# Four-layer transformer trunk with three attention mixers and feed-forward blocks

A Trainium2 kernel in Tile, and a series of changes to it. Each change is traced through the code, then its result is given.

The kernel runs four layers over 256 tokens, held as two 128-row tiles, each layer being one of three attention mixers followed by a feed-forward block. Weights stream through `next_unit`: a DMA on `nc.sync` fills one of four `raw` slots, ScalarE writes the rounded part `hi`, and VectorE or GPSIMD writes the remainder `lo`, so that TensorE can form near-fp32 products from two or three matmuls. In mixers B and C, `pairs` walks eight head pairs: `attend_s` computes scores and exponentials for round `r`, `attend_pv` applies the values for round `r - 1`, and the output projection's units are fetched and used along the way. Tile pools with fixed slot counts per tag hold the SBUF and PSUM buffers, and data dependencies order the engines. `issue_after` and `later` add extra order, holding weight splits behind chosen exponentials.

## The inputs

The reference program's inputs, by name, type and shape:

~~~text
x: float32 [1, 256, 1024]
rel_table: float32 [32, 16]
norm_gains: float32 [4, 4, 1024]
a_w_in: float32 [2, 1024, 9216]
a_w_o: float32 [2, 1024, 1024]
b_w_in: float32 [1, 1024, 1280]
b_sinks: float32 [1, 16]
b_w_o: float32 [1, 1024, 1024]
c_w_in: float32 [1, 1024, 1840]
c_cmp_pos: float32 [1, 2, 32, 64]
c_cmp_w1: float32 [1, 2, 2048, 256]
c_cmp_w2: float32 [1, 2, 256, 64]
c_w_o: float32 [1, 1024, 1024]
ffn_w_up: float32 [4, 1024, 5632]
ffn_conv_w: float32 [4, 3, 5632]
ffn_conv_b: float32 [4, 5632]
ffn_w_down: float32 [4, 2816, 1024]
~~~

## The kernel

This version passes the check below. Parts that the changes do not touch are left out, as marked.

~~~python
import math
from contextlib import ExitStack
import numpy as np
import concourse.bass as bass
import concourse.tile as tile
from concourse import mybir
from concourse.masks import make_identity
F32 = mybir.dt.float32
F32R = mybir.dt.float32r
BF16 = mybir.dt.bfloat16
AF = mybir.ActivationFunctionType
ALU = mybir.AluOpType
AX = mybir.AxisListType
PSUM = bass.MemoryType.PSUM
DRAM = bass.MemoryType.DRAM
P = 128
D = 1024
KB = D // P
S = 256
H = 16
HD = 64
NPAIR = H // 2
DEPTH = 4
N_MIXERS = 3
D_FF = 2816
NFF = D_FF // P
NUM_BUCKETS = 32
MAX_DISTANCE = 2048
EPS = 1e-6
BIG = 1e30
DILATIONS = ((128, 1), (512, 4), (2048, 16))
ROW_B, ROW_C, NROW = 1024, 1408, 1792
SCALE = 0.125
UNIT = 1024
U = 1
EVERY = 1
HOLD = 8
AHEAD = 8
ACT_LAG = 3
RAW = 4
ROWS = [slice(0, 64), slice(64, P)]
TILES = [slice(0, P), slice(P, S)]
TURNS = [slice(0, S, 2), slice(1, S, 2)]
WBUFS = 6
TUNED = {'DUPM': 'pool', 'EVC2': '0', 'EVC3': '0', 'CS': 'gg', 'CM': '13', 'BM': '13', 'FREE': '0', 'EVB1': '0', 'EVB4': '0', 'EVC1': '0', 'EVC4': '0', 'EVF': '0', 'BS': 'gv', 'AS': 'vv', 'AEV': '3', 'TAIL': '2', 'CH1': '1', 'CR4': '0', 'CR6': '0', 'BR4': '0', 'BR6': '1', 'XF': '5', 'XA': '4', 'XB': '4', 'XC': '2', 'PFH': '1', 'WARM': '0', 'RG': 'V', 'ORD': '1', 'E1': '3', 'G1': '1', 'X1': '1', 'GATE': 'G', 'CH0': '0', 'CW0': '9', 'CW1': '9', 'PB': '6', 'PTB': '3', 'VHB': '0', 'VHC': '0', 'BPO': '4', 'CPO': '4', 'BLAG': '1', 'CLAG': '1', 'FDB': 'v', 'FDC': 'v', 'FD': 'v', 'FDL': 'v', 'QB': '5', 'VB': '3', 'PA': '6', 'BA': '2', 'AO': '0', 'AQ': '3', 'AV': '0'}
XF = int(TUNED.get("XF", "3"))
XA = int(TUNED.get("XA", "3"))
XB = int(TUNED.get("XB", "3"))
XC = int(TUNED.get("XC", "2"))
def EV(x):
    return int(TUNED.get("EV" + x, "0" if x == "F" else "1"))
BB = int(TUNED.get("BB", "4"))
FREE = int(TUNED.get("FREE", "1"))
TAIL = int(TUNED.get("TAIL", "2"))
ORD = int(TUNED.get("ORD", "1"))
GATE = TUNED.get("GATE", "D")
PB = int(TUNED.get("PB", "8"))
PTB = int(TUNED.get("PTB", "2"))
VB = int(TUNED.get("VB", "3"))
QBUFS = int(TUNED.get("QB", "6"))
def opt(name, default):
    return TUNED.get(name, default)
MIXER = [i % N_MIXERS for i in range(DEPTH)]
def unit_cols(w, cols):
    return w[:, cols].reshape(KB, P, -1).transpose(1, 0, 2).reshape(P, -1)
def tok_units(w):
    n = w.shape[1]
    k = UNIT // n
    blocks = w.reshape(KB, P, n).transpose(1, 0, 2)
    return [blocks[:, i : i + k].reshape(P, -1) for i in range(0, KB, k)]
def a_units(w_in, w_o):
    HQ = H * HD
    out = []
    def qk(hp):
        for g in range(3):
            for i in range(2):
                c0 = (g * 3 + i) * HQ + hp * P
                out.append(unit_cols(w_in, slice(c0, c0 + P)))
    def v(hp, groups):
        for g in groups:
            c0 = (g * 3 + 2) * HQ + hp * P
            both = w_in[:, c0 : c0 + 2 * P].reshape(KB, P, 2 * P).transpose(1, 0, 2)
            for half in range(2):
                out.append(both[:, 4 * half : 4 * half + 4].reshape(P, -1))
# ... lines 85 to 93 left out
def pair_cols(r):
    return np.concatenate([np.arange(r * HD, (r + 1) * HD), np.arange((8 + r) * HD, (9 + r) * HD)])
def b_units(w_in, w_o):
    HQ = H * HD
# ... lines 98 to 102 left out
def c_units(w_in, w1, w_o):
    HQ = H * HD
# ... lines 105 to 144 left out
def pack_conv(conv_w, conv_b):
    both = np.concatenate([conv_w, conv_b[:, None]], 1)
    return both.reshape(DEPTH, 4, 2, NFF, P).transpose(0, 4, 3, 2, 1).reshape(DEPTH, P, NFF * 8)
# ... lines 148 to 155 left out
def shape_constants():
# ... lines 157 to 176 left out
    return onehot, np.concatenate([mask_c, any_c, slot], 1).copy()
def halves(first, end):
    cut = max(first, end - 2)
    return [(k, h) for k in range(first, cut) for h in range(2)] + [(k, h) for h in range(2) for k in range(cut, end)]
class Trunk:
    def __init__(self, ctx, tc, ins, out, layers):
        self.tc, self.nc, self.ctx, self.ins, self.out, self.layers = tc, tc.nc, ctx, ins, out, layers
        nc = self.nc
        def pool(name, bufs=1, space=None):
            kw = {} if space is None else {"space": space}
            return ctx.enter_context(tc.tile_pool(name=name, bufs=bufs, **kw))
        self.const = pool("const")
        self.work = pool("work")
        self.small = pool("small", 6)
        self.wpool = pool("weights")
        self.dram = pool("scratch", 1, DRAM)
        self.psum = pool("psum", 1, PSUM)
        self.unit = 0
        self.behind = []
        self.marks = []
        self.bounds = {}
        self.att_layer = None
        self.pool_every = 0
        self.vhi = 0
    def ps_mm(self, name):
        return self.psum.tile([P, 512], F32, tag="mm", bufs=2, name=name)
    def ps_one(self, name):
        return self.psum2.tile([P, 512], F32, tag="one", bufs=2, name=name)
    def ps_big(self, name):
        return self.psum2.tile([P, 2, 512], F32, tag="big", bufs=1, name=name)
    def ps_tr(self, name):
        return self.psum.tile([P, 512], F32, tag="tr", bufs=2, name=name)
    def ps_ot(self, name):
        return self.psum.tile([P, 512], F32, tag="ot", bufs=2, name=name)
    def ps_y(self, t, name):
        if t == 1 and self.two_banks:
            y = self.ps_big(f"y1_{name}")
            return [y[:, i] for i in range(2)]
        return [(self.ps_mm, self.ps_one)[t](f"y{t}_{i}_{name}") for i in range(2)]
    def split(self, hi, lo, src, engine=None, vh=False):
        if vh:
            self.nc.vector.tensor_copy(hi, src)
        else:
            self.nc.scalar.activation(hi, src, AF.Copy)
        (engine or self.nc.vector).tensor_tensor(lo, src, hi.bitcast(F32), op=ALU.subtract)
    def load(self, c):
        raw = self.wpool.tile([P, U * UNIT], F32, tag="raw", bufs=RAW, name=f"raw{c}")
        self.nc.sync.dma_start(raw, self.ins["weights"][c])
        return raw
    def next_unit(self, pool=None):
        nc = self.nc
        u = self.unit
        if u in self.at_unit:
            self.at_unit.pop(u)()
        self.unit += 1
        c, j = divmod(u, U)
        self.behind = [x for x in self.behind if u < x[0] + x[2]]
        self.bounds[u] = [ins for first, others, _ in self.behind if u >= first for ins in others]
        with ExitStack() as ctx:
            for ins in self.bounds.pop(u - RAW, ()):
                ctx.enter_context(self.tc.issue_after(ins))
            if j == 0:
                self.raw = self.ahead.pop(0) if self.ahead else self.load(c)
        pool, bufs = pool or (self.wpool, WBUFS)
        hi = pool.tile([P, UNIT], F32R, tag="wh", bufs=bufs, name=f"wh{u}")
        lo = pool.tile([P, UNIT], F32R, tag="wl", bufs=bufs, name=f"wl{u}")
        with ExitStack() as ctx:
            for ins in self.bounds[u]:
                ctx.enter_context(self.tc.issue_after(ins))
            gp = self.pool_every and u % self.pool_every == 0
            vh = self.vhi and u % self.vhi == 0
            self.split(hi, lo, self.raw[:, j * UNIT : (j + 1) * UNIT], nc.gpsimd if gp else None, vh)
        return hi, lo
    def mm3(self, out, lhs, rhs, start, stop):
        lh, ll = lhs
        rh, rl = rhs
        mm = self.nc.tensor.matmul
        mm(out, lh, rh, start=start, stop=False)
        mm(out, lh, rl, start=False, stop=False)
        return mm(out, ll, rh, start=False, stop=stop)
    def setup(self):
        nc, ins = self.nc, self.ins
        self.h = [self.const.tile([P, D], F32, name=f"h{t}") for t in range(2)]
        for i in range(2):
            half = slice(i * 512, (i + 1) * 512)
            nc.sync.dma_start(self.h[0][:, half], ins["x"][:P, half])
        self.att_begin(self.layers[0])
        place = (self.att, "v", VB) if MIXER[self.layers[0]] == 0 else (self.att, "gain", 2)
        gain = self.gain(self.layers[0], 0, place, nc.sync)
        self.ahead = [self.load(0), self.load(1)]
        if int(TUNED.get("X1", "1")):
            self.ahead += [self.load(2), self.load(3)]
            nc.sync.dma_start(self.h[1], ins["x"][P:])
        else:
            nc.sync.dma_start(self.h[1], ins["x"][P:])
            self.ahead += [self.load(2), self.load(3)]
        self.ident = self.const.tile([P, P], F32, name="ident")
        make_identity(nc, self.ident)
        self.neg_half = self.const.tile([P, 1], F32, name="neg_half")
        nc.gpsimd.memset(self.neg_half, -0.5)
        return gain
    def bias_setup(self):
        nc, ins = self.nc, self.ins
        if self.rows is not None:
            return
        self.rows = self.dram.tile([H, NROW], F32, name="rows")
        with self.tc.tile_pool(name="setup", bufs=1) as sp:
            onehot = sp.tile([64, NROW], F32, name="onehot")
            nc.sync.dma_start(onehot, ins["onehot"])
            table = sp.tile([64, 32], F32, name="table")
            nc.gpsimd.memset(table, 1.0)
            nc.sync.dma_start(table[:NUM_BUCKETS, :H], ins["rel_table"])
            rows = sp.tile([H, NROW], F32, name="rows_sb")
            for i in range(4):
                n = NROW // 4
                ps = self.ps_mm(f"rows_ps{i}")
                nc.tensor.matmul(ps[:32, :n], table, onehot[:, i * n : (i + 1) * n], start=True, stop=True)
                nc.vector.tensor_copy(rows[:, i * n : (i + 1) * n], ps[:H, :n])
            nc.sync.dma_start(self.rows, rows)
    def toeplitz(self, dst, head, first, *dims):
        base = self.rows[0:1, 0:1]
        dims = dims or ([1, P], [1, dst.shape[-1]])
        src = bass.AP(base.tensor, base.offset + head * NROW + first, [list(x) for x in dims])
        self.nc.sync.dma_start(dst, src)
    def rstd(self, ms, name):
        nc = self.nc
        v = self.small.tile([P, 1], F32, tag="v", name=f"v_{name}")
        nc.vector.tensor_scalar(v, ms[:, 0:1], ms[:, 1:2], EPS, op0=ALU.add, op1=ALU.add)
        r = self.small.tile([P, 1], F32, tag="r", name=f"r_{name}")
        self.p_last = nc.gpsimd.tensor_tensor(r, v, self.neg_half, op=ALU.pow)
        return r
    def gain(self, layer, n, place, queue=None):
        pool, tag, bufs = place
        g = pool.tile([P, D], F32, tag=tag, bufs=bufs, name=f"gain{layer}_{n}")
        row = self.ins["norm_gains"][layer, n : n + 1]
        (queue or self.nc.gpsimd).dma_start(g, bass.AP(row.tensor, row.offset, [[0, P], [1, D]]))
        return g
    def square(self, ms, i, x, name):
        junk = self.work.tile([P, 512], BF16, tag="junk", bufs=1, name=f"junk_{name}_{i}")
        return self.nc.scalar.activation(junk, x, AF.Square, scale=D**-0.5, accum_out=ms[:, i : i + 1])
    def post_norm(self, t, y, g, name):
        nc = self.nc
        ms = self.small.tile([P, 2], F32, tag="ms", name=f"ms_{name}")
        z = self.work.tile([P, 2, 512], F32, tag="z", bufs=2, name=f"z_{name}")
        def gained(i):
            nc.vector.tensor_tensor(z[:, i], y[i], g[:, i * 512 : (i + 1) * 512], op=ALU.mult)
# ... lines 323 to 330 left out
    def pre_norm(self, t, g, name):
        nc = self.nc
        ms = self.small.tile([P, 2], F32, tag="ms", name=f"ms_{name}")
        for i in range(2):
            square = self.square(ms, i, self.h[t][:, i * 512 : (i + 1) * 512], name)
        z = self.work.tile([P, D], F32, tag="z", bufs=2, name=f"z_{name}")
# ... lines 337 to 356 left out
    def new_yT(self, name):
        return [self.work.tile([P, KB, S], F32R, tag=f"yT{i}", bufs=1, name=f"yT{i}_{name}") for i in range(2)]
    def proj(self, out, yT, unit):
        hi, lo = (u.rearrange("p (k n) -> p k n", k=KB) for u in unit)
        for k in range(KB):
            last = self.mm3(out, (hi[:, k], lo[:, k]), (yT[0][:, k], yT[1][:, k]), k == 0, k == KB - 1)
        return last
# ... lines 364 to 371 left out
    def early(self, yT, outs, late, more):
        nc = self.nc
        units = [self.next_unit() for _ in range(6)]
        both = [self.ps_ot(f"early{self.unit}_{t}") for t in range(2)]
        for t in range(2):
            if t == 1:
                late()
            self.proj_tok(TILES[t], both[t], yT, units[:4], 2)
            tok = self.work.tile([P, 512], F32, tag="z", bufs=2, name=f"tok{self.unit}_{t}")
            nc.scalar.activation(tok, both[t], AF.Copy)
            last = self.proj_tok(TILES[t], more[:, t * S : (t + 1) * S], yT, units[4:])
            with self.tc.issue_after(last.ins):
                for n in range(4):
                    nc.tensor.transpose(outs[n][:, t * P : (t + 1) * P], tok[:, n * P : (n + 1) * P], self.ident)
    def turn(self, more, n, after):
        nc = self.nc
        tok = self.work.tile([P, 512], F32, tag="z", bufs=2, name=f"tok{self.unit}")
        tok = tok[:, : 2 * n * P].rearrange("p (t n) -> p t n", t=2)
        nc.scalar.activation(tok, more.rearrange("p (t n) -> p t n", t=2)[:, :, : n * P], AF.Copy)
        out = self.ps_tr(f"turn{self.unit}")
        with self.tc.issue_after(after.ins):
            for t in range(2):
                for j in range(n):
                    nc.tensor.transpose(out[:, j * S + t * P : j * S + (t + 1) * P], tok[:, t, j * P : (j + 1) * P], self.ident)
        return out
    def rows_mm(self, y, xT, unit, half, start, stop):
        sl = slice(half * 512, half * 512 + 512)
        return self.mm3(y[half], xT, (unit[0][:, sl], unit[1][:, sl]), start, stop)
    @staticmethod
    def backwards(x):
        ap = [list(a) for a in x.ap]
        return bass.AP(x.tensor, x.offset + ap[-1][1] - 1, ap[:-1] + [[-1, ap[-1][1]]])
    def stats(self, n, name):
        return [self.small.tile([P, n], F32, tag=f"{w}{n}", bufs=6, name=f"{w}_{name}") for w in ("nm", "den")]
    def exps(self, p, s, bias, st, c, floor=BIG, n=None):
        nc = self.nc
        nm, den = (x[:, c : c + 1] for x in st)
        nc.vector.tensor_tensor_reduce(p if n is None else p[:, :n], s, self.backwards(bias), -SCALE, floor, ALU.add, ALU.min, nm)
        self.marks.append(nc.scalar.activation(p, p, AF.Exp, bias=nm, scale=-1.0, accum_out=den))
    def later(self, mark, n=1):
        self.behind.append((self.unit, [mark.ins], n))
    def scale(self, p, rden, c, more=None, how="v"):
        if how == "a":
            assert more is None
            self.nc.scalar.activation(p, p, AF.Copy, scale=rden[:, c : c + 1])
            return
        eng = self.nc.gpsimd if how == "g" else self.nc.vector
        if more is None:
            eng.tensor_scalar(p, p, rden[:, c : c + 1], None, op0=ALU.mult)
        else:
            eng.tensor_scalar(p, p, rden[:, c : c + 1], more, op0=ALU.mult, op1=ALU.mult)
    def p_transposed(self, parts, name):
        nc = self.nc
        ps = self.ps_tr(f"pT_{name}")
        for i, x in enumerate(parts):
            nc.tensor.transpose(ps[:, i * P : (i + 1) * P], x, self.ident)
        n = len(parts) * P
        pt = self.att.tile([P, 2, self.pt_cols], F32R, tag="pt", bufs=self.pt_bufs, name=f"pt_{name}")
        self.split(pt[:, 0, :n], pt[:, 1, :n], ps[:, :n])
        return pt
    def pv(self, out, v, parts, name, start, stop):
        mm = self.nc.tensor.matmul
        if not self.padded:
            pt = self.p_transposed(parts, name)
            mm(out, v[0], pt[:, :, :S], start=start, stop=False)
            mm(out[:, :, P:], v[1], pt[:, :, S:], start=False, stop=stop)
            return
        pt = self.padded_t(parts, name)
        for kt in range(2):
            sl = slice(0, S) if kt else slice(S, 2 * S)
            for i in range(2):
                mm(out[:, 0], v[kt], pt[i][:, sl], start=start and kt == 0 and i == 0, stop=stop and kt == 1 and i == 1)
    def padded_t(self, parts, name):
        ps = self.ps_tr(f"pT_{name}")
        for i, x in enumerate((parts[2], parts[0], parts[1])):
            self.nc.tensor.transpose(ps[:, i * P : (i + 1) * P], x, self.ident)
        pt = self.pts[self.n_pt % len(self.pts)]
        self.n_pt += 1
        self.split(pt[0][:, P:], pt[1][:, P:], ps[:, : 3 * P])
        return pt
    def fold(self, o, a, ps, name, how):
        nc = self.nc
        me, other = ROWS[a], ROWS[1 - a]
        if self.padded:
            tmp = self.att.tile([P, S], F32, tag="tmp", bufs=2, name=f"tmp_{name}")
            if how == "V":
                nc.vector.tensor_copy(tmp[me], ps[other, 0])
            else:
                nc.scalar.activation(tmp[me], ps[other, 0], AF.Copy)
            nc.vector.tensor_tensor(o, ps[me, 0], tmp[me], op=ALU.add)
            return
        tmp = self.att.tile([P, 2, S], F32, tag="tmp", bufs=int(opt("TB", "1")), name=f"tmp_{name}")
        nc.scalar.activation(tmp[me, 0], ps[other, 0], AF.Copy)
        nc.vector.tensor_tensor(tmp[me, 0], ps[me, 0], tmp[me, 0], op=ALU.add)
        if a == 0 and how == "v":
            nc.vector.tensor_tensor(o, ps[me, 1], tmp[me, 0], op=ALU.add)
        else:
            nc.scalar.activation(tmp[me, 1], ps[:HD, 1], AF.Copy)
            (nc.vector if how == "v" else nc.gpsimd).tensor_tensor(o, tmp[me, 1], tmp[me, 0], op=ALU.add)
    def att_begin(self, L):
        if L == self.att_layer:
# ... lines 473 to 478 left out
        self.att = self.att_ctx.enter_context(self.tc.tile_pool(name="att", bufs=1))
        self.oT = [self.att.tile([P, NPAIR, S], F32R, name=f"oT{i}") for i in range(2)]
        self.padded = MIXER[L] and opt("PAD" + "ABC"[MIXER[L]], "1") == "1"
        if self.padded:
            self.pts = [[self.att.tile([P, 2 * S], F32R, name=f"pt{n}_{i}") for i in range(2)] for n in range(self.pt_bufs)]
# ... lines 484 to 489 left out
    def p_tiles(self, shapes, name):
        return [self.att.tile([P, *x], F32, tag=f"p{i}", bufs=self.p_bufs, name=f"p{i}_{name}") for i, x in enumerate(shapes)]
    def o_done(self, hp, o, turned=False):
        out = [x[:, hp] for x in self.oT]
        if turned:
            out = [x.rearrange("p (m t) -> p t m", t=2) for x in out]
            o = o.rearrange("p (t m) -> p t m", t=2)
        self.split(*out, o)
    def out_proj(self, name, more, gains=False):
        pool = self.att_ctx.enter_context(self.tc.tile_pool(name="more", bufs=1))
        if gains:
            self.prefetch(pool)
        units = []
        y = [None, None]
        def fetch(n):
            while len(units) < n:
                units.append(self.next_unit((pool, more) if len(units) >= NPAIR - more else None))
        self.fetch = fetch
        def part(t, k, half):
            if y[t] is None:
                y[t] = self.ps_y(t, name)
            x = [o[:, k, t * P : (t + 1) * P] for o in self.oT]
            return self.rows_mm(y[t], x, units[k], half, k == 0, k == NPAIR - 1)
        return part, y
    def out_early(self, part, k):
        for half in range(2):
            part(0, k, half)
    def out_done(self, part, y, done, finish):
        for k in range(NPAIR - HOLD):
            for half in range(2):
# ... lines 520 to 543 left out
    def mixer_a(self, yT, L, finish, late):
# ... lines 545 to 554 left out
        def proj_v(jobs, late=None, then=None):
# ... lines 556 to 563 left out
            for i, (hp, g) in enumerate(jobs):
# ... lines 565 to 567 left out
                v = att.tile([P, 8, P], F32R, tag="v" if g else "v0", bufs=VB if g else 3, name=f"vt{L}_{hp}_{g}")
# ... lines 569 to 573 left out
        def attend_s(hp):
            for a in range(2):
                name = f"{L}_{hp}_{a}"
                head = 2 * hp + a
                ps = [att.tile([P, 4, P], F32, tag="p", bufs=self.p_bufs, name=f"p{name}_{t}") for t in range(2)]
                nm, den = self.stats(2, name)
                for t in range(2):
                    bias = att.tile([P, 4 * P], F32, tag="bias", bufs=int(opt("BA", "3")), name=f"bias{name}_{t}")
                    far = bias[:, :S].rearrange("p (g k) -> p g k", g=2)
                    self.toeplitz(far, head, 0, (1, P), (S, 2), (1, P))
                    self.toeplitz(bias[:, S:], head, 2 * S + t, (2, P), (1, S))
                    s = self.ps_big(f"s{name}_{t}").rearrange("p a (u h k) -> p (a u) h k", u=2, h=2)
                    for g in range(3):
                        x = qkt[hp, g][:, a]
                        if g:
                            self.mm_s(s[:, 1 + g], x[:, 0, TURNS[t]], x[:, 1:, TURNS[t]], True, True)
                        else:
                            for i in range(2):
                                self.mm_s(s[:, :2, 0], x[:, 0, TURNS[t]], x[:, 1 + i], i == 0, i == 1)
                    far = self.backwards(bias[:, :S])
                    nc.vector.tensor_tensor(far, s[:, 2:, 1], far, op=ALU.add)
                    p, mn = ps[t], nm[:, t : t + 1]
                    nc.vector.tensor_tensor_reduce(p, s[:, :, 0], self.backwards(bias), -SCALE, BIG, ALU.add, ALU.min, mn)
                    self.marks.append(nc.scalar.activation(p, p, AF.Exp, bias=mn, scale=-1.0, accum_out=den[:, t : t + 1]))
                nc.vector.reciprocal(den, den)
                for t in range(2):
                    self.scale(ps[t], den, t, None, opt("AS", "vv")[t])
                probs[hp, a] = ps
# ... lines 602 to 617 left out
        def out_tile(hp, a):
            return self.ps_ot(f"ot{L}_{hp}_{a}").rearrange("p (h t m) -> p h t m", h=2, t=2)
        def folded(hp, ots, how):
            o = att.tile([P, S], F32, tag="o", bufs=1, name=f"o{L}_{hp}")
            for a in range(2):
                self.fold(o[ROWS[a]], a, ots[a].rearrange("p h t m -> p h (t m)"), f"{L}_{hp}_{a}", how)
            self.o_done(hp, o, True)
        def attend_pv(hp, how):
            ots = []
            for a in range(2):
                ps = out_tile(hp, a)
                pv_near(hp, a, ps)
                pv_far(hp, a, ps)
                ots.append(ps)
            folded(hp, ots, how)
# ... lines 633 to 635 left out
        qkp = qk_ctx.enter_context(self.tc.tile_pool(name="qk", bufs=1))
        self.qks = [qkp.tile([P, 2, 3, S], F32R, name=f"qk{i}") for i in range(QBUFS)]
# ... lines 638 to 644 left out
        for hp in range(NPAIR - 2):
# ... lines 646 to 650 left out
            if hp + 1 in (2, 4):
                proj_v([(hp + 1, 1), (hp + 1, 2)])
        hp = NPAIR - 2
        attend_s(hp)
        self.pool_every = int(opt("AQ", "0"))
        proj_qk(hp + 1)
        self.pool_every = int(opt("AV", "0"))
        attend_s(hp + 1)
        ots = [out_tile(hp, a) for a in range(2)]
        def then(g):
            for a in range(2):
                if g == 0:
                    pv_near(hp, a, ots[a])
                if g == 2:
                    pv_far(hp, a, ots[a])
        proj_v([(hp, g) for g in range(3)], None, then)
        qk_ctx.close()
        self.pool_every = int(opt("AO", "0"))
        part, y = self.out_proj(f"o{L}", XA, True)
        for k in range(NPAIR):
            self.later(self.marks[-4 + k // 2])
            self.fetch(k + 1)
        folded(hp, ots, fd)
        attend_pv(hp + 1, opt("FDL", "v"))
        self.later(self.marks[-1], 4)
        for k in range(NPAIR - 1):
            with ExitStack() as ctx:
                if k >= 2:
                    ctx.enter_context(self.tc.issue_after(self.s_last.ins))
                self.out_early(part, k)
        self.pool_every = 0
        self.out_done(part, y, NPAIR - 1, finish)
    def proj_pair(self, yT, r, q, then=None):
        ps = (self.ps_tr if then else self.ps_mm)(f"q{self.unit}")
        for i in range(2):
            last = self.proj(ps[:, i * S : (i + 1) * S], yT, self.next_unit())
            if then and i == 0:
                then(last)
        self.q_done(q, r, ps)
    def q_done(self, q, r, ps):
        for a in range(2):
            me, other = ROWS[a], ROWS[1 - a]
            src = ps[me].rearrange("p (r s) -> p r s", r=2)
            self.nc.scalar.activation(q[me, r : r + 2, a], src, AF.Copy)
            self.nc.vector.tensor_tensor(q[other, r : r + 2, a], src, q[me, r : r + 2, a].bitcast(F32), op=ALU.subtract)
    def k_done(self, kd, kl, ps):
        nc = self.nc
        src = ps.rearrange("p (i s) -> p i s", s=S)
        for a in range(2):
            for half in range(2):
                nc.scalar.activation(kd[ROWS[half], :, a], src[ROWS[a]], AF.Copy)
            me = ROWS[a]
            nc.gpsimd.memset(kl[ROWS[1 - a], :, a].bitcast(F32), 0.0)
            nc.vector.tensor_tensor(kl[me, :, a], src[me], kd[me, :, a].bitcast(F32), op=ALU.subtract)
    def mm_s(self, out, q, k, start, stop):
        with ExitStack() as ctx:
            if self.s_last is not None and ORD:
                ctx.enter_context(self.tc.issue_after(self.s_last.ins))
            self.s_last = self.nc.tensor.matmul(out, q, k, start=start, stop=stop)
    def qk(self, out, q, k, kl):
        self.mm_s(out, q, k, True, False)
        self.mm_s(out, q, kl, False, True)
    def ps_s(self, one, name):
        return [(self.ps_one if one else self.ps_mm)(f"s{name}_{i}") for i in range(2)]
    def early_q(self, yT, q, late, more):
        tiles = [self.ps_mm(f"q{self.unit}_{r}") for r in range(2)]
        self.early(yT, [x[:, i * S : (i + 1) * S] for x in tiles for i in range(2)], late, more)
        for r in range(2):
            self.q_done(q, 2 * r, tiles[r])
    def pairs(self, yT, q, attend_s, attend_pv, L, finish, hook=None):
        part, y, done = None, None, 0
        self.n_out = 0
        self.marks = []
        per = 4 if MIXER[L] == 1 else 8
        for r in range(NPAIR):
            with ExitStack() as ctx:
                if r == 0:
                    for x in self.first:
                        ctx.enter_context(self.tc.issue_after(x.ins))
                attend_s(r)
            X = "BC"[MIXER[L] - 1]
            G = lambda k, d: int(TUNED.get(X + k, d))
            if r == 0:
                if MIXER[L] == 2:
                    self.pool_every = EV("C3")
            for c in range(2):
                if hook and r == G(f"H{c}", c):
                    hook[0](c)
                if hook and r == G(f"W{c}", c):
                    hook[1](c)
            if r == 0 and MIXER[L] == 2:
                self.proj_pair(yT, 4, q)
            if r == 0:
                self.proj_pair(yT, 6, q)
            if r == 1:
                self.pool_every = EV("C4" if MIXER[L] == 2 else "B4")
                self.vhi = int(TUNED.get("VH" + X, "0"))
                part, y = self.out_proj(f"o{L}", XB if MIXER[L] == 1 else XC)
            while part and self.n_out < min(NPAIR, 2 * r):
                self.later(self.marks[-1 - per])
                self.n_out += 1
                self.fetch(self.n_out)
            if r >= 1:
                attend_pv(r - 1)
            while r >= G("PO", 4) and done < r - G("LAG", 1):
                self.out_early(part, done)
                done += 1
        attend_pv(NPAIR - 1)
        self.later(self.marks[-1], 4)
        self.pool_every = self.vhi = 0
        self.out_done(part, y, done, finish)
    def mixer_b(self, yT, L, finish, late):
        nc, ins = self.nc, self.ins
        self.att_begin(L)
        att = self.att
        sink = att.tile([P, H], F32, name="sink")
        row = ins["b_sinks"][L // N_MIXERS : L // N_MIXERS + 1]
        nc.sync.dma_start(sink, bass.AP(row.tensor, row.offset, [[0, P], [1, H]]))
        nsink = att.tile([P, H], F32, name="nsink")
        nc.scalar.activation(nsink, sink, AF.Copy, scale=-1.0)
        q = att.tile([P, NPAIR, 2, S], F32R, name="q")
        more = self.ps_one(f"kv{L}")
        self.early_q(yT, q, late, more)
        self.prefetch(att)
        self.bias_setup()
        kd, kl = (att.tile([P, 1, 2, S], F32R, name=x) for x in ("kd", "kl"))
        self.proj_pair(yT, 4, q, lambda last: self.k_done(kd, kl, self.turn(more, 1, last)[:, :S]))
        v = att.tile([P, 2, 2, 2, P], F32R, name="v")
        nc.gpsimd.memset(v.bitcast(F32), 0.0)
        src = more.rearrange("p (t x g b) -> p t x g b", t=2, x=2, b=HD)[:, :, 1]
        own = [v[:, :, :, i, :HD] for i in range(2)]
        own = [bass.AP(x.tensor, x.offset, [list(x.ap[0]), list(x.ap[1]), [x.ap[2][0] + HD, 2], list(x.ap[3])]) for x in own]
        self.split(*own, src)
        probs = {}
        def attend_s(r):
            name = f"{L}_{r}"
            st = self.stats(4, name)
            ss = self.ps_s(str(r) not in TUNED.get("BM", "13"), name)
            for a in range(2):
                head = r + 8 * a
                bias = att.tile([P, 1, S], F32, tag="bias", bufs=BB, name=f"bias{name}_{a}")
                self.toeplitz(bias[:, 0], head, ROW_B)
                p = att.tile([P, P + S + 2], F32, tag="p", bufs=self.p_bufs, name=f"p{name}_{a}")
                ends = p[:, P : P + 1]
                ends = bass.AP(ends.tensor, ends.offset, [list(ends.ap[0]), [S + 1, 2]])
                own = nsink[:, head : head + 1]
                nc.gpsimd.tensor_copy(ends, bass.AP(own.tensor, own.offset, [list(own.ap[0]), [0, 2]]))
                pp = [p[:, : P + 1], p[:, P + 1 :]]
                s = ss[a].rearrange("p (t k) -> p t k", t=2)
                for t in range(2):
                    self.qk(s[:, t], q[:, r, a, TILES[t]], kd[:, 0, a], kl[:, 0, a])
                for t in range(2):
                    n = (t + 1) * P
                    self.exps(pp[t], s[:, t, :n], bias[:, 0, :n], st, 2 * a + t, own, n)
                probs[r, a] = pp
            nc.vector.reciprocal(st[1], st[1])
            for a in range(2):
                for t in range(2):
                    n = (t + 1) * P
                    sc = st[1][:, 2 * a + t : 2 * a + t + 1]
                    sc = bass.AP(sc.tensor, sc.offset, [list(sc.ap[0]), [0, n]])
                    nc.gpsimd.tensor_tensor(probs[r, a][t][:, :n], probs[r, a][t][:, :n], sc, op=ALU.mult)
        def attend_pv(r):
            o = self.ps_ot(f"ot{L}_{r}")[:, :S]
            for a in range(2):
                pp = probs.pop((r, a))
                pt = self.padded_t([pp[0][:, :P], pp[1][:, :P], pp[1][:, P:S]], f"{L}_{r}_{a}")
                for kt in range(2):
                    sl = slice(0, S) if kt else slice(S, 2 * S)
                    self.mm3(o, [v[:, kt, a, i] for i in range(2)], [x[:, sl] for x in pt], a == kt == 0, a == kt == 1)
            self.o_done(r, o)
        self.pairs(yT, q, attend_s, attend_pv, L, finish)
    def compress(self, att, ps, L, kc, vc, slot):
        nc, ins = self.nc, self.ins
        posT = att.tile([P, 2, 32], F32, name="posT")
        nc.sync.dma_start(posT, ins["cmp_pos"])
        w2 = att.tile([P, 2, 2, P], F32, name="w2")
        nc.sync.dma_start(w2, ins["cmp_w2"])
        cT = att.tile([P, 2, S + 32], F32, name="cT")
        nc.gpsimd.memset(cT[:, :, S:], 0.0)
        nc.scalar.activation(cT[:, :, :S], ps.rearrange("p (a b) -> p a b", a=2), AF.Copy)
        hid = att.tile([32, 2, 256], F32, name="hid")
        for i in range(2):
            xf = att.tile([P, 16, 2, 16], F32, tag="xf", bufs=1, name=f"xf{i}")
            for g in range(2):
                gp = slice(64 * g, 64 * g + 64)
                for jj in range(2):
                    win = cT[gp, i, jj : jj + 2 * 16].rearrange("p (m e) -> p m e", e=2)[:, :, 0:1]
                    src = bass.AP(win.tensor, win.offset, [list(win.ap[0]), [2, 16], [16, 16]])
                    pos = posT[gp, i].rearrange("p (m e) -> p m e", e=2)[:, :, jj : jj + 1]
                    pos = bass.AP(pos.tensor, pos.offset, [list(pos.ap[0]), [2, 16], [0, 16]])
                    nc.vector.tensor_tensor(xf[64 * jj : 64 * jj + 64, :, g], src, pos, op=ALU.add)
            xs = [att.tile([P, 16, 32], F32R, tag=f"xs{j}", bufs=2, name=f"xs{i}_{j}") for j in range(2)]
            self.split(xs[0], xs[1], xf.rearrange("p m g c -> p m (g c)"))
# ... lines 845 to 856 left out
        hidT = att.tile([P, 2, 32], F32, name="hidT")
        if "T" in GATE: self.first = [nc.vector.tensor_copy(hidT.rearrange("p a b -> p (a b)"), ps[:, :64]), g1]
        else: self.first = [nc.scalar.activation(hidT.rearrange("p a b -> p (a b)"), ps[:, :64], AF.Copy)]
        hidV = att.tile([P, 2, 4, 32], F32, name="hidV")
# ... lines 861 to 880 left out
        vhl = att.tile([P, P], F32R, name="vhl")
# ... lines 882 to 884 left out
    def mixer_c(self, yT, L, finish, late):
# ... lines 886 to 888 left out
        self.cst = att.tile([P, 280], F32, name="cst")
        nc.gpsimd.dma_start(self.cst, ins["masks"])
        slot = self.cst[:, 272:280]
        kc = [att.tile([P, 2, 32], F32R, name=f"kc{i}") for i in range(2)]
        for x in kc:
            nc.gpsimd.memset(x.bitcast(F32), 0.0)
        vc = att.tile([P, 8, P], F32R, name="vc")
        q = att.tile([P, NPAIR, 2, S], F32R, name="q")
# ... lines 897 to 900 left out
        v = att.tile([P, 8, P], F32R, name="v")
# ... lines 902 to 909 left out
        kd, kl = (att.tile([P, 2, 2, S], F32R, name=x) for x in ("kd", "kl"))
# ... lines 911 to 913 left out
        gT = self.work.tile([P, D], F32, tag="z", bufs=2, name="gT")[:, :S]
# ... lines 915 to 918 left out
        gate = att.tile([P, 2, 3 * H], F32, name="gate")
        nc.vector.tensor_scalar(gate, ps[:, :S].rearrange("p (t n) -> p t n", t=2)[:, :, : 3 * H], 0.5, 0.5, op0=ALU.mult, op1=ALU.add)
        self.pool_every = EV("C2")
        with self.tc.tile_pool(name="cmp", bufs=1) as cp:
            self.compress(cp, cc, L, kc, vc, slot)
        flats, pcs, probs = {}, {}, {}
        def compressed(c):
            lT = self.work.tile([P, D], F32, tag="z", bufs=2, name=f"lT{c}")[:, :S]
# ... lines 927 to 936 left out
            n = att.tile([P, 2, 8, 16], F32, tag="nc", bufs=1, name=f"nc{c}")
# ... lines 938 to 940 left out
            m = self.small.tile([P, 16], F32, tag="m16", bufs=2, name=f"mc{c}")
# ... lines 942 to 945 left out
            den = self.small.tile([P, 16], F32, tag="d16", bufs=2, name=f"dc{c}")
# ... lines 947 to 957 left out
        def weights(c):
# ... lines 959 to 962 left out
            pc = att.tile([P, 2, S], F32R, tag="pc", bufs=2, name=f"pc{c}")
            self.split(pc[:, 0], pc[:, 1], ps[:, :S])
            pcs[c] = pc
        def attend_s(r):
            for a in range(2):
                name = f"{L}_{r}_{a}"
                head = r + 8 * a
                bias = att.tile([P, 1, S], F32, tag="bias", bufs=BB, name=f"bias{name}")
                self.toeplitz(bias[:, 0], head, ROW_C)
                pp = self.p_tiles([(2, P), (2, S)], name)
                st = self.stats(4, name)
                ss = self.ps_s(a == 0 or str(r) not in TUNED.get("CM", "01234"), name)
                for t in range(2):
                    n = (t + 1) * P
                    s = ss[t][:, : 2 * n].rearrange("p (b k) -> p b k", b=2)
                    self.qk(s, q[:, r, a, TILES[t]], kd[:, :, a, :n], kl[:, :, a, :n])
                    for br in range(2):
                        self.exps(pp[t][:, br], s[:, br], bias[:, 0, :n], st, 2 * t + br)
                nc.vector.reciprocal(st[1], st[1])
                CS = TUNED.get("CS", "vv")
                if "g" in CS:
                    gsel = gate[:, :, H + head : H + head + 1]
                    gsel = bass.AP(gsel.tensor, gsel.offset, [list(gsel.ap[0]), [3 * H, 2], [H, 2]])
                    rg = self.small.tile([P, 4], F32, tag="rg", bufs=4, name=f"rg_{name}")
                    (nc.gpsimd if "G" in TUNED.get("RG", "V") else nc.vector).tensor_tensor(rg.rearrange("p (t b) -> p t b", t=2), st[1].rearrange("p (t b) -> p t b", t=2), gsel, op=ALU.mult)
                for t in range(2):
                    if CS[t] == "g":
                        n = (t + 1) * P
                        sc = rg[:, 2 * t : 2 * t + 1]
                        sc = bass.AP(sc.tensor, sc.offset, [list(sc.ap[0]), [1, 2], [0, n]])
                        nc.gpsimd.tensor_tensor(pp[t], pp[t], sc, op=ALU.mult)
                        continue
                    for br in range(2):
                        c = (br + 1) * H + head
                        self.scale(pp[t][:, br], st[1], 2 * t + br, gate[:, t, c : c + 1])
                probs[r, a] = pp
        def attend_pv(r):
            o = att.tile([P, S], F32, tag="o", bufs=1, name=f"o{L}_{r}")
            for a in range(2):
                name = f"{L}_{r}_{a}"
                pp = probs.pop((r, a))
                ps = self.ps_ot(f"ot{name}").rearrange("p (h q) -> p h q", h=2)
                n = 2 * (r % 4) + a
                for br in range(2):
                    parts = [pp[0][:, br], pp[1][:, br, :P], pp[1][:, br, P:]]
                    self.pv(ps, [v[:, 4 * k + 2 * br + a] for k in range(2)], parts, f"{name}_{br}", br == 0, False)
                if r // 4 not in pcs:
                    weights(r // 4)
                pc = pcs[r // 4]
                if self.padded:
                    for i in range(2):
                        nc.tensor.matmul(ps[:, 0], vc[:, n], pc[:, i], start=False, stop=i == 1)
                else:
                    nc.tensor.matmul(ps, vc[:, n], pc, start=False, stop=True)
                self.fold(o[ROWS[a]], a, ps, name, opt("FDC", "p"))
            self.o_done(r, o)
        self.pairs(yT, q, attend_s, attend_pv, L, finish, (compressed, weights))
    def ffn(self, yT, L, finish, late):
        nc = self.nc
        with self.tc.tile_pool(name="ffn", bufs=1) as fp:
            cw = fp.tile([P, NFF, 2, 4], F32, name="cw")
            nc.sync.dma_start(cw, self.ins["conv"][L])
            act = [fp.tile([P, NFF, S], F32R, name=f"act{i}") for i in range(2)]
            def activate(i, ps):
                c = fp.tile([P, 2, S], F32, tag="c", bufs=2, name=f"c{L}_{i}")
# ... lines 1028 to 1036 left out
                g = fp.tile([P, S], F32, tag="g", bufs=2, name=f"g{L}_{i}")
# ... lines 1038 to 1056 left out
            y = [self.ps_y(t, f"ff{L}") for t in range(2)]
            def part(t, k, unit, half):
                x = [a[:, k, t * P : (t + 1) * P] for a in act]
                return self.rows_mm(y[t], x, unit, half, k == 0, k == NFF - 1)
# ... lines 1061 to 1075 left out
    def run(self):
# ... lines 1077 to 1095 left out
        for n, L in enumerate(self.layers):
            for sub in range(2):
                yT, zs, was = state["yT"], z, name
                def late():
                    self.transpose_in(1, zs[1], yT, f"{was}_1")
                def prefetch(pool):
                    place = (pool, "gain", 2)
                    gains[L, 1 + 2 * sub] = self.gain(L, 1 + 2 * sub, place)
                    if nxt:
                        gains[nxt] = self.gain(*nxt, place)
# ... lines 1106 to 1119 left out
                with self.tc.tile_pool(name=f"psum{L}_{sub}", bufs=1, space=PSUM) as self.psum2:
# ... lines 1121 to 1126 left out
def trunk_kernel(tc, ins, out, layers=tuple(range(DEPTH))):
    with ExitStack() as ctx:
        Trunk(ctx, tc, ins, out, layers).run()
# ... lines 1130 to 1146 left out
def kernel(**inputs):
# ... lines 1148 to 1152 left out
    for name, a in lay_out(inputs).items():
        a = np.ascontiguousarray(a)
        arrays[f"in_{name}_dram"] = a
        aps[name] = nc.dram_tensor(f"in_{name}_dram", a.shape, mybir.dt.from_np(a.dtype), kind="ExternalInput").ap()
    out = nc.dram_tensor("out_0_dram", (1, S, D), F32, kind="ExternalOutput").ap()
# ... lines 1158 to 1162 left out
~~~

## The check

Each version is built for the chip and then run in the instruction-level simulator with its race detector on. The run must end, and the outputs must be finite and agree with the reference within bounds. A version can fail by a data race (a PSUM bank conflict among them), a semaphore race, a deadlock, NaN or inf, wrong values, a read of memory that it has not written, or a refusal by the build. The simulator fills memory that was never written with NaN and refuses most reads of bytes that still belong to an earlier tile. Tile gives a tile its slot at its first write; tiles of one tag take their slots in the order in which the code first writes them, while other ready work may be reordered; a deadlock over slots is found when the kernel is built.

## Change 1, to the kernel above

~~~diff
--- before.py
+++ after.py
@@ -403,10 +403,10 @@
         return bass.AP(x.tensor, x.offset + ap[-1][1] - 1, ap[:-1] + [[-1, ap[-1][1]]])
     def stats(self, n, name):
         return [self.small.tile([P, n], F32, tag=f"{w}{n}", bufs=6, name=f"{w}_{name}") for w in ("nm", "den")]
-    def exps(self, p, s, bias, st, c, floor=BIG, n=None):
+    def exps(self, p, s, bias, st, c, floor=BIG):
         nc = self.nc
         nm, den = (x[:, c : c + 1] for x in st)
-        nc.vector.tensor_tensor_reduce(p if n is None else p[:, :n], s, self.backwards(bias), -SCALE, floor, ALU.add, ALU.min, nm)
+        nc.vector.tensor_tensor_reduce(p, s, self.backwards(bias), -SCALE, floor, ALU.add, ALU.min, nm)
         self.marks.append(nc.scalar.activation(p, p, AF.Exp, bias=nm, scale=-1.0, accum_out=den))
     def later(self, mark, n=1):
         self.behind.append((self.unit, [mark.ins], n))
@@ -436,19 +436,16 @@
             mm(out, v[0], pt[:, :, :S], start=start, stop=False)
             mm(out[:, :, P:], v[1], pt[:, :, S:], start=False, stop=stop)
             return
-        pt = self.padded_t(parts, name)
-        for kt in range(2):
-            sl = slice(0, S) if kt else slice(S, 2 * S)
-            for i in range(2):
-                mm(out[:, 0], v[kt], pt[i][:, sl], start=start and kt == 0 and i == 0, stop=stop and kt == 1 and i == 1)
-    def padded_t(self, parts, name):
         ps = self.ps_tr(f"pT_{name}")
         for i, x in enumerate((parts[2], parts[0], parts[1])):
             self.nc.tensor.transpose(ps[:, i * P : (i + 1) * P], x, self.ident)
         pt = self.pts[self.n_pt % len(self.pts)]
         self.n_pt += 1
         self.split(pt[0][:, P:], pt[1][:, P:], ps[:, : 3 * P])
-        return pt
+        for kt in range(2):
+            sl = slice(0, S) if kt else slice(S, 2 * S)
+            for i in range(2):
+                mm(out[:, 0], v[kt], pt[i][:, sl], start=start and kt == 0 and i == 0, stop=stop and kt == 1 and i == 1)
     def fold(self, o, a, ps, name, how):
         nc = self.nc
         me, other = ROWS[a], ROWS[1 - a]
@@ -700,7 +697,6 @@
             for half in range(2):
                 nc.scalar.activation(kd[ROWS[half], :, a], src[ROWS[a]], AF.Copy)
             me = ROWS[a]
-            nc.gpsimd.memset(kl[ROWS[1 - a], :, a].bitcast(F32), 0.0)
             nc.vector.tensor_tensor(kl[me, :, a], src[me], kd[me, :, a].bitcast(F32), op=ALU.subtract)
     def mm_s(self, out, q, k, start, stop):
         with ExitStack() as ctx:
@@ -775,12 +771,10 @@
         self.bias_setup()
         kd, kl = (att.tile([P, 1, 2, S], F32R, name=x) for x in ("kd", "kl"))
         self.proj_pair(yT, 4, q, lambda last: self.k_done(kd, kl, self.turn(more, 1, last)[:, :S]))
-        v = att.tile([P, 2, 2, 2, P], F32R, name="v")
-        nc.gpsimd.memset(v.bitcast(F32), 0.0)
+        v = att.tile([P, 4, P], F32R, name="v")
         src = more.rearrange("p (t x g b) -> p t x g b", t=2, x=2, b=HD)[:, :, 1]
-        own = [v[:, :, :, i, :HD] for i in range(2)]
-        own = [bass.AP(x.tensor, x.offset, [list(x.ap[0]), list(x.ap[1]), [x.ap[2][0] + HD, 2], list(x.ap[3])]) for x in own]
-        self.split(*own, src)
+        dst = v.rearrange("p (t g) (h b) -> p t g h b", t=2, h=2)
+        self.split(dst[:, :, :, 0], dst[:, :, :, 1], src)
         probs = {}
         def attend_s(r):
             name = f"{L}_{r}"
@@ -790,34 +784,38 @@
                 head = r + 8 * a
                 bias = att.tile([P, 1, S], F32, tag="bias", bufs=BB, name=f"bias{name}_{a}")
                 self.toeplitz(bias[:, 0], head, ROW_B)
-                p = att.tile([P, P + S + 2], F32, tag="p", bufs=self.p_bufs, name=f"p{name}_{a}")
-                ends = p[:, P : P + 1]
-                ends = bass.AP(ends.tensor, ends.offset, [list(ends.ap[0]), [S + 1, 2]])
-                own = nsink[:, head : head + 1]
-                nc.gpsimd.tensor_copy(ends, bass.AP(own.tensor, own.offset, [list(own.ap[0]), [0, 2]]))
-                pp = [p[:, : P + 1], p[:, P + 1 :]]
+                pp = self.p_tiles([(1, P), (1, S)], f"{name}_{a}")
                 s = ss[a].rearrange("p (t k) -> p t k", t=2)
                 for t in range(2):
                     self.qk(s[:, t], q[:, r, a, TILES[t]], kd[:, 0, a], kl[:, 0, a])
                 for t in range(2):
                     n = (t + 1) * P
-                    self.exps(pp[t], s[:, t, :n], bias[:, 0, :n], st, 2 * a + t, own, n)
+                    self.exps(pp[t][:, 0], s[:, t, :n], bias[:, 0, :n], st, 2 * a + t, nsink[:, head : head + 1])
                 probs[r, a] = pp
+            e = self.small.tile([P, 4], F32, tag="e", bufs=4, name=f"e_{name}")
+            both = sink[:, r : r + 1]
+            both = bass.AP(both.tensor, both.offset, [list(both.ap[0]), [8, 2], [0, 2]])
+            nc.vector.tensor_tensor(e.rearrange("p (a t) -> p a t", a=2), st[0].rearrange("p (a t) -> p a t", a=2), both, op=ALU.add)
+            nc.scalar.activation(e, e, AF.Exp)
+            nc.vector.tensor_tensor(st[1], st[1], e, op=ALU.add)
             nc.vector.reciprocal(st[1], st[1])
             for a in range(2):
                 for t in range(2):
-                    n = (t + 1) * P
-                    sc = st[1][:, 2 * a + t : 2 * a + t + 1]
-                    sc = bass.AP(sc.tensor, sc.offset, [list(sc.ap[0]), [0, n]])
-                    nc.gpsimd.tensor_tensor(probs[r, a][t][:, :n], probs[r, a][t][:, :n], sc, op=ALU.mult)
+                    if TUNED.get("BS", "vv")[t] == "g":
+                        sc = st[1][:, 2 * a + t : 2 * a + t + 1]
+                        sc = bass.AP(sc.tensor, sc.offset, [list(sc.ap[0]), [0, (t + 1) * P]])
+                        nc.gpsimd.tensor_tensor(probs[r, a][t][:, 0], probs[r, a][t][:, 0], sc, op=ALU.mult)
+                        continue
+                    self.scale(probs[r, a][t][:, 0], st[1], 2 * a + t, None)
         def attend_pv(r):
-            o = self.ps_ot(f"ot{L}_{r}")[:, :S]
+            o = att.tile([P, S], F32, tag="o", bufs=1, name=f"o{L}_{r}")
             for a in range(2):
+                name = f"{L}_{r}_{a}"
                 pp = probs.pop((r, a))
-                pt = self.padded_t([pp[0][:, :P], pp[1][:, :P], pp[1][:, P:S]], f"{L}_{r}_{a}")
-                for kt in range(2):
-                    sl = slice(0, S) if kt else slice(S, 2 * S)
-                    self.mm3(o, [v[:, kt, a, i] for i in range(2)], [x[:, sl] for x in pt], a == kt == 0, a == kt == 1)
+                ps = self.ps_ot(f"ot{name}").rearrange("p (h q) -> p h q", h=2)
+                parts = [pp[0][:, 0], pp[1][:, 0, :P], pp[1][:, 0, P:]]
+                self.pv(ps, [v[:, 2 * k + a] for k in range(2)], parts, name, True, True)
+                self.fold(o[ROWS[a]], a, ps, name, opt("FDB", "p"))
             self.o_done(r, o)
         self.pairs(yT, q, attend_s, attend_pv, L, finish)
     def compress(self, att, ps, L, kc, vc, slot):
~~~

The sink moves from an extra column of each probability tile into a separate `e` added to `st[1]`, mixer B's `v` holds both split parts in one block summed by `fold`, and `k_done` loses its `memset`. Two things are to be checked: whether `e` carries the sink's exponential relative to the minimum in `st[0]`, and whether every partition of `kl` that `qk` reads has been written.

`exps` starts its minimum from `floor`, here `nsink[:, head : head + 1]`, so column `2 * a + t` of `st[0]` holds minus the larger of the row's top score and its sink. `both` steps 8 over `a` and 0 over `t`, which sets `sink[r + 8 * a]` beside that column. `Exp` of the sum is the sink's term relative to the same `nm` that the score exponentials use, so `e` is right.

`kl` has 128 partitions and two blocks of 256 columns. The one line left in `k_done` that writes it is `nc.vector.tensor_tensor(kl[me, :, a], ...)` with `me = ROWS[a]`: partitions 0–63 of block 0 and 64–127 of block 1. `qk` passes `kl[:, 0, a]`, all 128 partitions, to `self.mm_s(out, q, kl, False, True)`.

In round 0, `a` = 0, that second matmul reads partitions 64–127 of block 0, whose bytes no line has written for this tile and which still belong to an earlier one. The read is refused. A chip would be harmed as well: `q_done` puts remainders in those partitions of `q`, and they would multiply stale bytes.

Verdict: it reads memory that it has not written, or goes out of bounds.

Result: the version read memory that it had not written, or went out of bounds.

~~~text
RuntimeError: Attempt to read data for sbuf tensor kl_6046 (id: 777) accessed memory that's potentially conflicting with
  - c0_20_5351 (line 1025, 
~~~

## Change 2, to the kernel above

~~~diff
--- before.py
+++ after.py
@@ -403,10 +403,10 @@
         return bass.AP(x.tensor, x.offset + ap[-1][1] - 1, ap[:-1] + [[-1, ap[-1][1]]])
     def stats(self, n, name):
         return [self.small.tile([P, n], F32, tag=f"{w}{n}", bufs=6, name=f"{w}_{name}") for w in ("nm", "den")]
-    def exps(self, p, s, bias, st, c, floor=BIG, n=None):
+    def exps(self, p, s, bias, st, c, floor=BIG):
         nc = self.nc
         nm, den = (x[:, c : c + 1] for x in st)
-        nc.vector.tensor_tensor_reduce(p if n is None else p[:, :n], s, self.backwards(bias), -SCALE, floor, ALU.add, ALU.min, nm)
+        nc.vector.tensor_tensor_reduce(p, s, self.backwards(bias), -SCALE, floor, ALU.add, ALU.min, nm)
         self.marks.append(nc.scalar.activation(p, p, AF.Exp, bias=nm, scale=-1.0, accum_out=den))
     def later(self, mark, n=1):
         self.behind.append((self.unit, [mark.ins], n))
@@ -436,19 +436,16 @@
             mm(out, v[0], pt[:, :, :S], start=start, stop=False)
             mm(out[:, :, P:], v[1], pt[:, :, S:], start=False, stop=stop)
             return
-        pt = self.padded_t(parts, name)
-        for kt in range(2):
-            sl = slice(0, S) if kt else slice(S, 2 * S)
-            for i in range(2):
-                mm(out[:, 0], v[kt], pt[i][:, sl], start=start and kt == 0 and i == 0, stop=stop and kt == 1 and i == 1)
-    def padded_t(self, parts, name):
         ps = self.ps_tr(f"pT_{name}")
         for i, x in enumerate((parts[2], parts[0], parts[1])):
             self.nc.tensor.transpose(ps[:, i * P : (i + 1) * P], x, self.ident)
         pt = self.pts[self.n_pt % len(self.pts)]
         self.n_pt += 1
         self.split(pt[0][:, P:], pt[1][:, P:], ps[:, : 3 * P])
-        return pt
+        for kt in range(2):
+            sl = slice(0, S) if kt else slice(S, 2 * S)
+            for i in range(2):
+                mm(out[:, 0], v[kt], pt[i][:, sl], start=start and kt == 0 and i == 0, stop=stop and kt == 1 and i == 1)
     def fold(self, o, a, ps, name, how):
         nc = self.nc
         me, other = ROWS[a], ROWS[1 - a]
@@ -775,12 +772,10 @@
         self.bias_setup()
         kd, kl = (att.tile([P, 1, 2, S], F32R, name=x) for x in ("kd", "kl"))
         self.proj_pair(yT, 4, q, lambda last: self.k_done(kd, kl, self.turn(more, 1, last)[:, :S]))
-        v = att.tile([P, 2, 2, 2, P], F32R, name="v")
-        nc.gpsimd.memset(v.bitcast(F32), 0.0)
+        v = att.tile([P, 4, P], F32R, name="v")
         src = more.rearrange("p (t x g b) -> p t x g b", t=2, x=2, b=HD)[:, :, 1]
-        own = [v[:, :, :, i, :HD] for i in range(2)]
-        own = [bass.AP(x.tensor, x.offset, [list(x.ap[0]), list(x.ap[1]), [x.ap[2][0] + HD, 2], list(x.ap[3])]) for x in own]
-        self.split(*own, src)
+        dst = v.rearrange("p (t g) (h b) -> p t g h b", t=2, h=2)
+        self.split(dst[:, :, :, 0], dst[:, :, :, 1], src)
         probs = {}
         def attend_s(r):
             name = f"{L}_{r}"
@@ -790,34 +785,38 @@
                 head = r + 8 * a
                 bias = att.tile([P, 1, S], F32, tag="bias", bufs=BB, name=f"bias{name}_{a}")
                 self.toeplitz(bias[:, 0], head, ROW_B)
-                p = att.tile([P, P + S + 2], F32, tag="p", bufs=self.p_bufs, name=f"p{name}_{a}")
-                ends = p[:, P : P + 1]
-                ends = bass.AP(ends.tensor, ends.offset, [list(ends.ap[0]), [S + 1, 2]])
-                own = nsink[:, head : head + 1]
-                nc.gpsimd.tensor_copy(ends, bass.AP(own.tensor, own.offset, [list(own.ap[0]), [0, 2]]))
-                pp = [p[:, : P + 1], p[:, P + 1 :]]
+                pp = self.p_tiles([(1, P), (1, S)], f"{name}_{a}")
                 s = ss[a].rearrange("p (t k) -> p t k", t=2)
                 for t in range(2):
                     self.qk(s[:, t], q[:, r, a, TILES[t]], kd[:, 0, a], kl[:, 0, a])
                 for t in range(2):
                     n = (t + 1) * P
-                    self.exps(pp[t], s[:, t, :n], bias[:, 0, :n], st, 2 * a + t, own, n)
+                    self.exps(pp[t][:, 0], s[:, t, :n], bias[:, 0, :n], st, 2 * a + t, nsink[:, head : head + 1])
                 probs[r, a] = pp
+            e = self.small.tile([P, 4], F32, tag="e", bufs=4, name=f"e_{name}")
+            both = sink[:, r : r + 1]
+            both = bass.AP(both.tensor, both.offset, [list(both.ap[0]), [8, 2], [0, 2]])
+            nc.vector.tensor_tensor(e.rearrange("p (a t) -> p a t", a=2), st[0].rearrange("p (a t) -> p a t", a=2), both, op=ALU.add)
+            nc.scalar.activation(e, e, AF.Exp)
+            nc.vector.tensor_tensor(st[1], st[1], e, op=ALU.add)
             nc.vector.reciprocal(st[1], st[1])
             for a in range(2):
                 for t in range(2):
-                    n = (t + 1) * P
-                    sc = st[1][:, 2 * a + t : 2 * a + t + 1]
-                    sc = bass.AP(sc.tensor, sc.offset, [list(sc.ap[0]), [0, n]])
-                    nc.gpsimd.tensor_tensor(probs[r, a][t][:, :n], probs[r, a][t][:, :n], sc, op=ALU.mult)
+                    if TUNED.get("BS", "vv")[t] == "g":
+                        sc = st[1][:, 2 * a + t : 2 * a + t + 1]
+                        sc = bass.AP(sc.tensor, sc.offset, [list(sc.ap[0]), [0, (t + 1) * P]])
+                        nc.gpsimd.tensor_tensor(probs[r, a][t][:, 0], probs[r, a][t][:, 0], sc, op=ALU.mult)
+                        continue
+                    self.scale(probs[r, a][t][:, 0], st[1], 2 * a + t, None)
         def attend_pv(r):
-            o = self.ps_ot(f"ot{L}_{r}")[:, :S]
+            o = att.tile([P, S], F32, tag="o", bufs=1, name=f"o{L}_{r}")
             for a in range(2):
+                name = f"{L}_{r}_{a}"
                 pp = probs.pop((r, a))
-                pt = self.padded_t([pp[0][:, :P], pp[1][:, :P], pp[1][:, P:S]], f"{L}_{r}_{a}")
-                for kt in range(2):
-                    sl = slice(0, S) if kt else slice(S, 2 * S)
-                    self.mm3(o, [v[:, kt, a, i] for i in range(2)], [x[:, sl] for x in pt], a == kt == 0, a == kt == 1)
+                ps = self.ps_ot(f"ot{name}").rearrange("p (h q) -> p h q", h=2)
+                parts = [pp[0][:, 0], pp[1][:, 0, :P], pp[1][:, 0, P:]]
+                self.pv(ps, [v[:, 2 * k + a] for k in range(2)], parts, name, True, True)
+                self.fold(o[ROWS[a]], a, ps, name, opt("FDB", "p"))
             self.o_done(r, o)
         self.pairs(yT, q, attend_s, attend_pv, L, finish)
     def compress(self, att, ps, L, kc, vc, slot):
~~~

The sink moves from an extra column of each probability tile into a separate `e` added to `st[1]`, and mixer B's `v` packs both split parts into one block whose products `fold` sums. Two things are to be checked: whether `st[1]` holds the full denominator, sink included, before `reciprocal`, and whether `fold` adds the matching row halves of `ps` for each `a`.

`accum_out=den` gives column `2 * a + t` of `st[1]` the sum of `exp(nm - p)` over that row's 128 or 256 columns. `nm` starts from `nsink` for the same head, so it is minus the maximum with the sink included. `both` reads `sink[r]` and `sink[r + 8]`, each for two `t`, and `e` becomes the exponential of `nm` plus the sink. `tensor_tensor(st[1], st[1], e, op=ALU.add)` stands before `reciprocal` on the same tile, so the denominator is whole.

`split` writes `hi` to columns 0–63 and `lo` to columns 64–127 of each of the four blocks of `v`, so all 512 columns are written without a `memset`. As the stationary operand, `v[:, 2 * k + a]` puts the `hi` product in rows 0–63 of `ps[:, 0]` and the `lo` product in rows 64–127. `fold` copies `ps[other, 0]` to `tmp[me]` and adds `ps[me, 0]`: for either `a` that is `hi` plus `lo`, landing in `o[ROWS[a]]`. The two calls fill all 128 rows before `o_done`. `k_done` still zeroes the opposite rows of `kl`.

Verdict: it passes the check.

Result: the version passed the check.

## Change 3, on top of change 2

~~~diff
--- before.py
+++ after.py
@@ -37,7 +37,6 @@
 HOLD = 8
 AHEAD = 8
 ACT_LAG = 3
-RAW = 4
 ROWS = [slice(0, 64), slice(64, P)]
 TILES = [slice(0, P), slice(P, S)]
 TURNS = [slice(0, S, 2), slice(1, S, 2)]
@@ -194,7 +193,6 @@
         self.unit = 0
         self.behind = []
         self.marks = []
-        self.bounds = {}
         self.att_layer = None
         self.pool_every = 0
         self.vhi = 0
@@ -220,7 +218,7 @@
             self.nc.scalar.activation(hi, src, AF.Copy)
         (engine or self.nc.vector).tensor_tensor(lo, src, hi.bitcast(F32), op=ALU.subtract)
     def load(self, c):
-        raw = self.wpool.tile([P, U * UNIT], F32, tag="raw", bufs=RAW, name=f"raw{c}")
+        raw = self.wpool.tile([P, U * UNIT], F32, tag="raw", bufs=4, name=f"raw{c}")
         self.nc.sync.dma_start(raw, self.ins["weights"][c])
         return raw
     def next_unit(self, pool=None):
@@ -230,19 +228,17 @@
             self.at_unit.pop(u)()
         self.unit += 1
         c, j = divmod(u, U)
-        self.behind = [x for x in self.behind if u < x[0] + x[2]]
-        self.bounds[u] = [ins for first, others, _ in self.behind if u >= first for ins in others]
-        with ExitStack() as ctx:
-            for ins in self.bounds.pop(u - RAW, ()):
-                ctx.enter_context(self.tc.issue_after(ins))
-            if j == 0:
-                self.raw = self.ahead.pop(0) if self.ahead else self.load(c)
+        if j == 0:
+            self.raw = self.ahead.pop(0) if self.ahead else self.load(c)
         pool, bufs = pool or (self.wpool, WBUFS)
         hi = pool.tile([P, UNIT], F32R, tag="wh", bufs=bufs, name=f"wh{u}")
         lo = pool.tile([P, UNIT], F32R, tag="wl", bufs=bufs, name=f"wl{u}")
         with ExitStack() as ctx:
-            for ins in self.bounds[u]:
-                ctx.enter_context(self.tc.issue_after(ins))
+            self.behind = [x for x in self.behind if u < x[0] + x[2]]
+            for first, others, _ in self.behind:
+                if u >= first:
+                    for ins in others:
+                        ctx.enter_context(self.tc.issue_after(ins))
             gp = self.pool_every and u % self.pool_every == 0
             vh = self.vhi and u % self.vhi == 0
             self.split(hi, lo, self.raw[:, j * UNIT : (j + 1) * UNIT], nc.gpsimd if gp else None, vh)
@@ -664,12 +660,13 @@
         qk_ctx.close()
         self.pool_every = int(opt("AO", "0"))
         part, y = self.out_proj(f"o{L}", XA, True)
-        for k in range(NPAIR):
-            self.later(self.marks[-4 + k // 2])
+        for k in range(4):
+            self.later(self.marks[-3 + k // 2])
             self.fetch(k + 1)
         folded(hp, ots, fd)
         attend_pv(hp + 1, opt("FDL", "v"))
-        self.later(self.marks[-1], 4)
+        self.later(self.marks[-1], NPAIR + 4)
+        self.fetch(NPAIR)
         for k in range(NPAIR - 1):
             with ExitStack() as ctx:
                 if k >= 2:
@@ -718,7 +715,6 @@
         part, y, done = None, None, 0
         self.n_out = 0
         self.marks = []
-        per = 4 if MIXER[L] == 1 else 8
         for r in range(NPAIR):
             with ExitStack() as ctx:
                 if r == 0:
@@ -739,17 +735,20 @@
                 self.proj_pair(yT, 4, q)
             if r == 0:
                 self.proj_pair(yT, 6, q)
-            if r == 1:
+            if r == G("PO", 4):
                 self.pool_every = EV("C4" if MIXER[L] == 2 else "B4")
                 self.vhi = int(TUNED.get("VH" + X, "0"))
                 part, y = self.out_proj(f"o{L}", XB if MIXER[L] == 1 else XC)
-            while part and self.n_out < min(NPAIR, 2 * r):
-                self.later(self.marks[-1 - per])
-                self.n_out += 1
-                self.fetch(self.n_out)
+                per = len(self.marks) // (r + 1)
+            if part:
+                want = NPAIR if r == NPAIR - 1 else min(NPAIR, r + 1)
+                while self.n_out < want:
+                    self.later(self.marks[-1 - per if self.n_out <= r else -1])
+                    self.n_out += 1
+                    self.fetch(self.n_out)
             if r >= 1:
                 attend_pv(r - 1)
-            while r >= G("PO", 4) and done < r - G("LAG", 1):
+            while part and done < r - G("LAG", 1):
                 self.out_early(part, done)
                 done += 1
         attend_pv(NPAIR - 1)
~~~

Unit loads lose the `issue_after` wrapping over `bounds`, and output-projection units are fetched later, behind different exponential marks, in `mixer_a` and `pairs`. Two things are to be checked: whether each `raw` load can get its slot without waiting on a split held behind an exponential that needs a later transfer on the same queue, and whether every unit is fetched before `out_early` or `out_done` uses it.

`later` takes an entry of `marks`, and that list holds only exponentials already traced. In mixer B, `per` is 20 // 5 = 4: round 4 fetches five units behind the last exponential of round 3, and rounds 5, 6 and 7 fetch one each behind the last of the round before. `mixer_a` uses `marks[-3]`, `marks[-2]` and then `marks[-1]`. Each mark's bias transfer stands in the code before the unit's `load`. With 4 `raw` slots, a load that finds none free waits for the split of an earlier unit, and that split, where it is held at all, for such an earlier exponential or other work already traced; no wait points at a later `nc.sync` transfer.

`n_out` is 5, 6, 7 and 8 in rounds 4 to 7. `done < r - 1` lets `out_early` use units 0–2, then 3, 4 and 5, and all eight exist before `out_done`. In `mixer_a`, `self.fetch(NPAIR)` precedes the loop over units 0–6.

`part` is `None` until round 4, so `while part` starts `out_early` in the same round as in the version it starts from. The two `mm` slots of `y[0]` are thus taken after rounds 1 and 3, the only rounds whose scores `BM` and `CM` place there.

Verdict: it passes the check.

Result: the version passed the check.
